# Two-layer decoder: convolution, gated recurrence, cross-attention, feed-forward, RMS norms

A Trainium2 kernel in raw Bass for eight cores, and a series of changes to it. Each change is traced through the code, then its result is given.

The program is first recorded as a list of ops, each with an engine, a function and declared `reads` and `writes` tokens; `emit` then issues each engine's ops in list order, with the waits in `op.waits` before the op and a semaphore increment after it where one is wanted. Activations stay in SBUF as `xT` (residual, fp32), `hT` (normalised, bf16) and `aT` (mixer output), in tiles of 512 tokens, so 4 tiles for 2048 tokens. Weights stream through four slots that `take`, `free` and `refill` rotate. Matmuls fill eight PSUM banks, which `nps` hands out from a ring or a stage names directly. In `xa_stage` a loop over `k` runs scores, normalisation, transposition and the output product at staggered lags, reusing `aT` for `Mh` and `VW` and the `F` tiles for `PT` and `Ex[0]`; norms of last tiles are parked in `pending` and recorded later by `flush`.

## The inputs

The reference program's inputs, by name, type and shape, before any split over the cores:

~~~text
x: float32 [16, 2048, 1024]
mem: float32 [16, 256, 1024]
norm_mix: float32 [2, 1024]
conv_w_in: float32 [1, 1024, 3072]
conv_w: float32 [1, 3, 1024]
conv_w_out: float32 [1, 1024, 1024]
hgrn_w_in: float32 [1, 1024, 4096]
hgrn_w_out: float32 [1, 1024, 1024]
hgrn_norm: float32 [1, 1024]
hgrn_lb: float32 [2, 1024]
norm_xattn: float32 [2, 1024]
norm_mem: float32 [2, 1024]
xattn_w_q: float32 [2, 1024, 1024]
xattn_w_kv: float32 [2, 1024, 2048]
xattn_w_o: float32 [2, 1024, 1024]
norm_ffn: float32 [2, 1024]
ffn_w_in: float32 [2, 1024, 5632]
ffn_w_out: float32 [2, 2816, 1024]
final_norm: float32 [1024]
~~~

## The kernel

This version passes the check below. Parts that the changes do not touch are left out, as marked.

~~~python
import numpy as np
from contextlib import ExitStack
import concourse.bass as bass
import concourse.mybir as mybir
from concourse.bass_utils import run_bass_kernel_spmd
F32 = mybir.dt.float32
BF16 = mybir.dt.bfloat16
ALU = mybir.AluOpType
AF = mybir.ActivationFunctionType
D = 1024
DFF = 2816
MEM = 256
EPS = 1e-6
NSLOT = 4
EPOCH = 4096
ENGINES = ("pe", "act", "dve", "pool", "sp")
class Op:
    __slots__ = ("eng", "fn", "reads", "writes", "dma", "idx", "waits", "signal", "count", "semkey")
    def __init__(self, eng, fn, reads, writes, dma):
        self.eng = eng
        self.fn = fn
        self.reads = tuple(reads)
        self.writes = tuple(writes)
        self.dma = dma
        self.waits = {}
        self.signal = False
        self.count = 0
        self.semkey = None
class Prog:
    def __init__(self):
        self.ops = []
    def add(self, eng, fn, reads=(), writes=(), dma=None):
        op = Op(eng, fn, reads, writes, dma)
        op.idx = len(self.ops)
        self.ops.append(op)
        return op
    def pe(self, fn, reads=(), writes=()):
        return self.add("pe", fn, reads, writes)
    def act(self, fn, reads=(), writes=()):
        return self.add("act", fn, reads, writes)
    def dve(self, fn, reads=(), writes=()):
        return self.add("dve", fn, reads, writes)
    def pool(self, fn, reads=(), writes=()):
        return self.add("pool", fn, reads, writes)
    def dma(self, q, stream, fn, reads=(), writes=()):
        return self.add(q, fn, reads, writes, dma=stream)
# ... lines 47 to 119 left out
    def emit(self, sems, block, final_waits=()):
        per = {e: [o for o in self.ops if o.eng == e] for e in ENGINES}
        def run(name):
            def body(eng):
                for op in per[name]:
                    for k, v in op.waits.items():
                        eng.wait_ge(sems[k], v)
                    ins = op.fn(eng)
                    if op.signal:
                        ins.then_inc(sems[op.semkey], 16 if op.dma is not None else 1)
                if name == "sp":
                    for k, v in final_waits:
                        eng.wait_ge(sems[k], v)
            return body
# ... lines 134 to 138 left out
FFN_GROUPS = ((0, 8), (8, 8), (16, 6))
# ... lines 140 to 175 left out
def all_pieces():
    res = []
    for l in range(2):
        res.append(layer_pieces(l))
    return res
# ... lines 181 to 195 left out
def _fm(v):
    return np.asarray(v, np.float32).reshape(8, 128).T
CST_COLS = {}
def pack_consts(inputs):
    cols = []
    off = [0]
    def put(name, arr):
        CST_COLS[name] = (off[0], arr.shape[1])
        off[0] += arr.shape[1]
        cols.append(arr)
# ... lines 206 to 211 left out
    put("gn", _fm(inputs["hgrn_norm"][0]))
    for jj in range(3):
        put("cw%d" % jj, _fm(inputs["conv_w"][0][jj]))
    for jj in range(2):
        put("lb%d" % jj, _fm(inputs["hgrn_lb"][jj]))
    return np.ascontiguousarray(np.concatenate(cols, axis=1))
def const_tables():
    s = np.arange(128)
    tri = (s[:, None] <= s[None, :]).astype(np.float32)
    ident = np.eye(128, dtype=np.float32)
    return np.ascontiguousarray(np.concatenate([ident, tri], axis=1))
def build_program(S, NSEQ, nsub=6, final=True):
    NT = S // 512
    NL = S // 128
# ... lines 226 to 232 left out
    xd = nc.dram_tensor("xT", [NSEQ, D, S], F32, kind="ExternalInput").ap()
    md = nc.dram_tensor("memT", [NSEQ, D, MEM], F32, kind="ExternalInput").ap()
    wpd = nc.dram_tensor("wp", [npieces, 128, 8 * 512], F32, kind="ExternalInput").ap()
    cstd = nc.dram_tensor("cst", [128, ncst], F32, kind="ExternalInput").ap()
    ctabd = nc.dram_tensor("ctab", [128, 256], F32, kind="ExternalInput").ap()
    od = nc.dram_tensor("outT", [NSEQ, D, S], F32, kind="ExternalOutput").ap()
    P = Prog()
    es = ExitStack()
    sb = lambda name, shape, dt: es.enter_context(nc.sbuf_tensor(name, shape, dt))
    xT = sb("xT_sb", [128, 8, S], F32)
    hT = sb("hT_sb", [128, 8, S], BF16)
    aT = sb("aT_sb", [128, 8, S], BF16)
    slots = [sb("slot%d" % i, [128, 8, 512], BF16) for i in range(NSLOT)]
    NF, NB = 11, 12
    big = sb("F_sb", [128, NF, 512], F32)
# ... lines 248 to 275 left out
    psb = [es.enter_context(nc.psum_tensor("ps%d" % i, [128, 512], F32)) for i in range(8)]
    ps_state = {"n": 0}
    ps_state["ring"] = list(range(8))
    def nps():
        r = ps_state["ring"]
        b = r[ps_state["n"] % len(r)]
        ps_state["n"] += 1
        return b
    def cc(name, c=None):
        o, n = CST_COLS[name]
        if c is None:
            return cst[:, o:o + n]
        return cst[:, o + c:o + c + 1]
# ... lines 289 to 303 left out
    def xtok(c, tt):
        return ("x", c, tt)
    def htok(tt):
        return ("h", tt)
    def atok(c, tt):
        return ("a", c, tt)
    def norm_squares(src_fn, N, reads, btmps, cs):
        for c in cs:
            bi = btmps[c % len(btmps)]
            P.act(lambda e, c=c, bi=bi: e.activation(out=Bp[bi][:, 0:N], in_=src_fn(c), func=AF.Square),
                  reads=[reads(c)], writes=[("B", bi)])
    def norm_sums(pb, N, btmps, cs):
        for c in cs:
            bi = btmps[c % len(btmps)]
            P.pe(lambda e, c=c, bi=bi: e.matmul(psb[pb][:, 0:N], lhsT=onesb[:], rhs=Bp[bi][:, 0:N],
                                                start=(c == 0), stop=(c == 7)),
                 reads=[("B", bi), "onesb"], writes=[("ps", pb)])
    def norm_root(N, ftmp, pb):
        P.act(lambda e: e.activation(out=Fp[ftmp][:, 0:N], in_=psb[pb][:, 0:N], func=AF.Ln,
                                     bias=EPS, scale=1.0 / D),
              reads=[("ps", pb)], writes=[("F", ftmp)])
        P.act(lambda e: e.activation(out=Fp[ftmp][:, 0:N], in_=Fp[ftmp][:, 0:N], func=AF.Exp, scale=-0.5),
              reads=[("F", ftmp)], writes=[("F", ftmp)])
    def norm_apply(src_fn, g_name, N, reads, out_fn, out_writes, ftmp, cs):
        for c in cs:
            P.dve(lambda e, c=c: e.scalar_tensor_tensor(out=out_fn(c), in0=src_fn(c), scalar=cc(g_name, c),
                                                        in1=Fp[ftmp][:, 0:N], op0=ALU.mult, op1=ALU.mult),
                  reads=[reads(c), ("F", ftmp), "cst"], writes=[out_writes(c)])
    def norm_scale(src_fn, g_name, N, reads, out_fn, out_writes, ftmp, pb):
        norm_root(N, ftmp, pb)
        norm_apply(src_fn, g_name, N, reads, out_fn, out_writes, ftmp, range(8))
    def norm_tile(src_fn, g_name, N, reads, out_fn, out_writes, ftmp, btmps):
        pb = nps()
        n = len(btmps)
        for c0 in range(0, 8, n):
            cs = range(c0, min(8, c0 + n))
            norm_squares(src_fn, N, reads, btmps, cs)
            norm_sums(pb, N, btmps, cs)
        norm_scale(src_fn, g_name, N, reads, out_fn, out_writes, ftmp, pb)
    pending = []
    def flush():
        while pending:
            pending.pop(0)()
    def norm_late(src_fn, g_name, N, reads, out_fn, out_writes, ftmp, after=None):
        btmps = list(range(8))
        norm_squares(src_fn, N, reads, btmps, range(8))
        def rest():
            pb = nps()
            norm_sums(pb, N, btmps, range(8))
            norm_scale(src_fn, g_name, N, reads, out_fn, out_writes, ftmp, pb)
            if after is not None:
                after()
        pending.append(rest)
    def out_stage(slot, stok, info, after_tile=None):
        _, p, nkc = info
        for tt in range(NT):
            ts = slice(tt * 512, (tt + 1) * 512)
            for mo in range(4):
                pb = nps()
                ca = p * 4 + mo
                for kc in range(nkc):
                    P.pe(lambda e, kc=kc, mo=mo, pb=pb, ts=ts: e.matmul(
                        psb[pb][:], lhsT=slot[:, kc, mo * 128:(mo + 1) * 128], rhs=aT[:, kc, ts],
                        start=(kc == 0), stop=(kc == nkc - 1)),
                        reads=[stok, atok(kc, tt)], writes=[("ps", pb)])
                P.dve(lambda e, ca=ca, pb=pb, ts=ts: e.tensor_tensor(out=xT[:, ca, ts], in0=psb[pb][:],
                                                                     in1=xT[:, ca, ts], op=ALU.add),
                      reads=[("ps", pb), xtok(ca, tt)], writes=[xtok(ca, tt)])
            if after_tile is not None:
                after_tile(tt)
    def norm_args(g_name, tt):
        ts = slice(tt * 512, (tt + 1) * 512)
        return (lambda c: xT[:, c, ts], g_name, 512, lambda c: xtok(c, tt), lambda c: hT[:, c, ts], lambda c: htok(tt))
    def norm_one(g_name, tt, late=None):
        args = norm_args(g_name, tt)
        if late is None:
            norm_tile(*args, ftmp=9 + tt % 2, btmps=list(range(8)))
        else:
            norm_late(*args, ftmp=late)
    def lagged(g_name, late):
        def hook(tt):
            if tt >= 1:
                norm_one(g_name, tt - 1)
            if tt == NT - 1:
                norm_one(g_name, tt, late)
        return hook
    vstate = {"n": 0}
    def conv_in(slot, stok, m, tts):
        for tt in tts:
            ts = slice(tt * 512, (tt + 1) * 512)
# ... lines 394 to 396 left out
            if tt == 0:
                P.pool(lambda e, vb=vb: e.memset(vb[:, 0:2], 0.0), writes=[vtk])
            else:
                P.pool(lambda e, vb=vb: e.tensor_copy(out=vb[:, 0:2], in_=car[:, m, :]), reads=[("car", m)], writes=[vtk])
            pbs = []
            for sec in range(3):
                pb = nps()
                pbs.append(pb)
                for kc in range(8):
                    P.pe(lambda e, kc=kc, sec=sec, pb=pb, ts=ts: e.matmul(
                        psb[pb][:], lhsT=slot[:, kc, sec * 128:(sec + 1) * 128], rhs=hT[:, kc, ts],
                        start=(kc == 0), stop=(kc == 7)),
                        reads=[stok, htok(tt)], writes=[("ps", pb)])
            pgb, pgc, pu = pbs
            fu, fz = 2 + (tt % 2), 4 + (tt % 2)
# ... lines 412 to 419 left out
            P.act(lambda e, vb=vb, fz=fz, m=m: e.activation(out=Fp[fz], in_=vb[:, 2:514], func=AF.Copy,
                                                            scale=cc("cw2", m)),
                  reads=[vtk, "cst"], writes=[("F", fz)])
            P.dve(lambda e, vb=vb, fz=fz, m=m: e.scalar_tensor_tensor(out=Fp[fz], in0=vb[:, 1:513],
# ... lines 424 to 430 left out
            P.dve(lambda e, pgb=pgb, fz=fz, m=m, ts=ts: e.tensor_tensor(out=aT[:, m, ts], in0=psb[pgb][:],
                                                                        in1=Fp[fz], op=ALU.mult),
                  reads=[("ps", pgb), ("F", fz)], writes=[atok(m, tt)])
    def conv_stage(take, free, after):
        held = [take() for _ in range(4)]
        k = 0
        for tts in ((0, 1), (2,), (3,)):
            for m in range(4):
                for tt in tts:
                    conv_in(*held[m], m, (tt,))
                    if k in after:
                        after[k]()
                    k += 1
                if tts == (3,):
                    free()
        for m in range(4, 8):
            conv_in(*take(), m, range(NT))
            free()
    def ffn_in(slot, stok, lc0):
        for tt in range(NT):
            if tt == 1:
                flush()
            ts = slice(tt * 512, (tt + 1) * 512)
            for l2 in range(2):
                pa, pbk = nps(), nps()
                for (pb, co) in ((pa, l2 * 128), (pbk, 256 + l2 * 128)):
                    for kc in range(8):
                        P.pe(lambda e, kc=kc, pb=pb, co=co, ts=ts: e.matmul(
                            psb[pb][:], lhsT=slot[:, kc, co:co + 128], rhs=hT[:, kc, ts],
                            start=(kc == 0), stop=(kc == 7)),
                            reads=[stok, htok(tt)], writes=[("ps", pb)])
                fs = 6 + ((2 * tt + l2) % 2)
                lc = lc0 + l2
# ... lines 464 to 468 left out
    def bfview(ap, n):
        return ap.rearrange("p a b -> p (a b)").bitcast(BF16).rearrange("p (c t) -> p c t", c=n)
    memf = big[:, 0:4, :].rearrange("p a (b t) -> p (a b) t", b=2)
    memn = bfview(big[:, 4:6, :], 8)
    kT = bfview(big[:, 6:8, :], 8)
    vT = bsm[:, 8:12, :].rearrange("p a (b t) -> p (a b) t", b=2)
    Mh = aT[:, 0:4, :].rearrange("p a (b t) -> p (a b) t", b=2)
    VW = aT[:, 4:8, :].rearrange("p a (b t) -> p (a b) t", b=2)
    PT = [bfview(big[:, 4 * i:4 * i + 4, :], 8) for i in range(2)]
    PT_tok = [[("F", 4 * i + j) for j in range(4)] for i in range(2)]
    Ex = [big[:, 8:10, :].rearrange("p a b -> p (a b)"),
          gqk[:, 0:2, :].rearrange("p a b -> p (a b)")[:, 0:2048].bitcast(F32)]
    Ex_tok = [[("F", 8), ("F", 9)], [("gq", 0), ("gq", 1)]]
    Pn = [gqk[:, 2 + i, 0:1024] for i in range(2)]
    def m_tok(c):
        return [atok(c // 2, 2 * (c % 2)), atok(c // 2, 2 * (c % 2) + 1)]
    def w_tok(j):
        return m_tok(8 + j)
    def xa_mem(seq):
        mv = md[seq].rearrange("(c p) t -> p c t", p=128)
        P.dma("sp", "mem", lambda e: e.dma_start(out=memf, in_=mv), writes=[("F", i) for i in range(4)])
    def xa_memnorm(l):
        norm_tile(lambda c: memf[:, c, :], "g_mem%d" % l, MEM, lambda c: ("F", c // 2),
                  lambda c: memn[:, c, :], lambda c: ("F", 4 + c // 4), ftmp=8, btmps=[8, 9, 10, 11])
    def copy_out(k, out, src, scale, reads, writes):
        if k % 2 == 0:
            P.act(lambda e: e.activation(out=out, in_=src, func=AF.Copy, scale=scale), reads=reads, writes=writes)
        elif scale == 1.0:
            P.dve(lambda e: e.tensor_copy(out=out, in_=src), reads=reads, writes=writes)
        else:
            P.dve(lambda e: e.tensor_scalar(out=out, in0=src, scalar1=scale, scalar2=None, op0=ALU.mult),
                  reads=reads, writes=writes)
    def xa_chan(slot, stok, p, dst, dtok, scale):
        for jj in range(2):
            pb = nps()
            for k2 in range(2):
                j = jj * 2 + k2
                for kc in range(8):
                    P.pe(lambda e, kc=kc, j=j, k2=k2, pb=pb: e.matmul(
                        psb[pb][:, k2 * 256:(k2 + 1) * 256], lhsT=slot[:, kc, j * 128:(j + 1) * 128], rhs=memn[:, kc, :],
                        start=(kc == 0 and k2 == 0), stop=(kc == 7 and k2 == 1)),
                        reads=[stok, ("F", 4), ("F", 5)], writes=[("ps", pb)])
            d0 = p * 4 + jj * 2
            copy_out(jj, dst[:, d0:d0 + 2, :].rearrange("p a b -> p (a b)"), psb[pb][:], scale, [("ps", pb)], dtok(d0))
    def xa_fold(slot, stok, p):
        for cq in range(4):
            c = p * 4 + cq
            for hp in range(2):
                pb = nps()
                for h2 in range(2):
                    h = hp * 2 + h2
                    for dd in range(2):
                        P.pe(lambda e, h=h, h2=h2, dd=dd, pb=pb, cq=cq: e.matmul(
                            psb[pb][:, h2 * 256:(h2 + 1) * 256], lhsT=slot[:, 2 * h + dd, cq * 128:(cq + 1) * 128],
                            rhs=kT[:, 2 * h + dd, :], start=(h2 == 0 and dd == 0), stop=(h2 == 1 and dd == 1)),
                            reads=[stok, ("F", 6), ("F", 7)], writes=[("ps", pb)])
                copy_out(hp, Mh[:, c, hp * 512:(hp + 1) * 512], psb[pb][:], 1.0, [("ps", pb)], m_tok(c))
    def xa_vw(slot, stok, p):
        for j in range(8):
            h, mc = j // 2, j % 2
            pb = nps()
            for dd in range(2):
                P.pe(lambda e, dd=dd, pb=pb, h=h, mc=mc: e.matmul(
                    psb[pb][:], lhsT=vT[:, 2 * h + dd, mc * 128:(mc + 1) * 128], rhs=slot[:, 2 * h + dd, :],
                    start=(dd == 0), stop=(dd == 1)),
                    reads=[stok, ("B", 8 + h)], writes=[("ps", pb)])
            copy_out(j, VW[:, j, p * 512:(p + 1) * 512], psb[pb][:], 1.0, [("ps", pb)], w_tok(j))
    def xa_stage(take, free, g_next):
        S_BANKS, T_BANKS, O_BANKS = [0, 1, 2, 3], [4, 5], [6, 7]
        ps_state["ring"] = list(range(8))
        scale = 1.0 / 16.0
        for p in range(2):
            xa_chan(*take(), p, kT, lambda d0: [("F", 6 + d0 // 4)], scale)
            free()
        for p in range(2):
            xa_fold(*take(), p)
            free()
            if p == 0:
                flush()
        NS = 4 * NT
        nout = {"n": 0}
        def scores(k):
            e_i = k % 2
            tt = k // 4
            tk = slice(k * 128, (k + 1) * 128)
            for hp in range(2):
                pb = S_BANKS[2 * e_i + hp]
                for c in range(8):
                    P.pe(lambda e, c=c, hp=hp, pb=pb: e.matmul(
                        psb[pb][:], lhsT=hT[:, c, tk], rhs=Mh[:, c, hp * 512:(hp + 1) * 512],
                        start=(c == 0), stop=(c == 7)),
                        reads=[htok(tt)] + m_tok(c), writes=[("ps", pb)])
            for hp in range(2):
                pb = S_BANKS[2 * e_i + hp]
                P.dve(lambda e, hp=hp, pb=pb: e.tensor_reduce(
                    out=xmx[e_i][:, 2 * hp:2 * hp + 2], in_=psb[pb][:].rearrange("p (h t) -> p h t", h=2),
                    axis=mybir.AxisListType.X, op=ALU.max, negate=True),
                    reads=[("ps", pb)], writes=[("xmx", e_i, hp)])
                for h2 in range(2):
                    h = 2 * hp + h2
                    P.act(lambda e, h=h, h2=h2, pb=pb: e.activation(
                        out=Ex[e_i][:, h * 256:(h + 1) * 256], in_=psb[pb][:, h2 * 256:(h2 + 1) * 256], func=AF.Exp,
                        bias=xmx[e_i][:, h:h + 1], scale=1.0, accum_out=xden[e_i][:, h:h + 1]),
                        reads=[("ps", pb), ("xmx", e_i, hp)], writes=Ex_tok[e_i] + [("xden", e_i)])
        def normalise(k):
            e_i = k % 2
            P.dve(lambda e: e.reciprocal(out=xden[e_i][:], in_=xden[e_i][:]), reads=[("xden", e_i)],
                  writes=[("xden", e_i)])
            rb = xden[e_i][:].unsqueeze(2).to_broadcast([128, 4, 256])
            P.pool(lambda e: e.tensor_tensor(out=Pn[e_i].rearrange("p (h t) -> p h t", h=4),
                                             in0=Ex[e_i].rearrange("p (h t) -> p h t", h=4), in1=rb, op=ALU.mult),
                   reads=Ex_tok[e_i] + [("xden", e_i)], writes=[("gk", e_i)])
        def turn(k):
            e_i, tt, s_ = k % 2, k // 4, k % 4
            pb = T_BANKS[k % 2]
            pv = psb[pb][:].bitcast(BF16)
            for j in range(8):
                P.pe(lambda e, j=j: e.transpose(pv[:, j * 128:(j + 1) * 128], Pn[e_i][:, j * 128:(j + 1) * 128], identb[:]),
                     reads=[("gk", e_i), "identb"], writes=[("ps", pb)])
            P.act(lambda e: e.activation(out=PT[tt % 2][:, :, s_ * 128:(s_ + 1) * 128],
                                         in_=pv[:, 0:1024].rearrange("p (j t) -> p j t", j=8), func=AF.Copy),
                  reads=[("ps", pb)], writes=PT_tok[tt % 2])
        def emit_out(tt, q):
            ts = slice(tt * 512, (tt + 1) * 512)
            for ca in (2 * q, 2 * q + 1):
                pb = O_BANKS[nout["n"] % 2]
                nout["n"] += 1
                for j in range(8):
                    P.pe(lambda e, j=j, ca=ca, pb=pb: e.matmul(
                        psb[pb][:], lhsT=VW[:, j, ca * 128:(ca + 1) * 128], rhs=PT[tt % 2][:, j, :],
                        start=(j == 0), stop=(j == 7)),
                        reads=PT_tok[tt % 2] + w_tok(j), writes=[("ps", pb)])
                P.dve(lambda e, ca=ca, pb=pb: e.tensor_tensor(out=xT[:, ca, ts], in0=psb[pb][:], in1=xT[:, ca, ts],
                                                              op=ALU.add),
                      reads=[("ps", pb), xtok(ca, tt)], writes=[xtok(ca, tt)])
            a = norm_args(g_next, tt)
            norm_squares(a[0], 512, a[3], list(range(8)), (2 * q, 2 * q + 1))
        LAG = 2
        for k in range(NS + LAG + 4):
            if k < NS:
                scores(k)
            if 2 <= k < 6:
                ps_state["ring"] = O_BANKS
                if k < 4:
                    xa_chan(*take(), k - 2, vT, lambda d0: [("B", 8 + d0 // 2)], 1.0)
                else:
                    xa_vw(*take(), k - 4)
                free()
            n = k - 4 - LAG
            m = n - 4
            if m >= 0:
                tt = m // 4
                a = norm_args(g_next, tt)
                if m % 4 == 0:
                    pb = T_BANKS[k % 2] if k >= NS + LAG else T_BANKS[(k + 1) % 2]
                    norm_sums(pb, 512, list(range(8)), range(8))
                    norm_root(512, 10, pb)
                norm_apply(*a, 10, (2 * (m % 4), 2 * (m % 4) + 1))
            if n >= 0:
                emit_out(n // 4, n % 4)
            if LAG - 1 <= k < NS + LAG - 1:
                normalise(k - LAG + 1)
            if LAG <= k < NS + LAG:
                turn(k - LAG)
        ps_state["ring"] = list(range(8))
        def rest():
            a = norm_args(g_next, NT - 1)
            pb = nps()
            norm_sums(pb, 512, list(range(8)), range(8))
            norm_scale(*a, 9, pb)
        pending.append(rest)
    def gla_stage(take, free):
        ps_state["ring"] = [0, 1, 2]
        for i in range(2):
            P.dve(lambda e, i=i: e.memset(gat[i], 0.0), writes=[("B", 8 + i)])
        XF = bsm[:, 10:12, :].rearrange("p a b -> p (a b)").bitcast(F32)
        TH = ((0, 1), (2, 3))
        LB, EM = (4, 5), (6, 7)
        SQ = ((8, 9), (10, 11))
# ... lines 648 to 650 left out
        def F(i):
            return XF if i == 11 else big[:, i, :]
        def ft(*ix):
            out = []
            for i in ix:
                out.extend([("B", 10), ("B", 11)] if i == 11 else [("F", i)])
            return out
        def pss():
            b = 3 + small["n"] % 2
            small["n"] += 1
            return b
        def pair(ix):
            return big[:, ix[0]:ix[0] + 2, :]
        def heads(ap):
            return ap.rearrange("p (h t) -> p h t", h=2)
        def fm_block(u, s, col):
            p, tt = units[u]
            slot, stk = wts[p][s]
            ts = slice(tt * 512, (tt + 1) * 512)
            pb = nps()
            for kc in range(8):
                P.pe(lambda e, kc=kc: e.matmul(psb[pb][:], lhsT=slot[:, kc, col:col + 128], rhs=hT[:, kc, ts],
                                               start=(kc == 0), stop=(kc == 7)),
                     reads=[stk, htok(tt)], writes=[("ps", pb)])
            return pb
        fbank = {}
        def d_f(u, h):
            fbank[h] = fm_block(u, 0, 256 + h * 128)
        def e_f(u, h):
            t, pb = TH[u % 2][h], fbank[h]
            P.act(lambda e: e.activation(out=F(t), in_=psb[pb][:], func=AF.Tanh, scale=0.5),
                  reads=[("ps", pb)], writes=ft(t))
        def d_q(u, h):
            t = SQ[u % 2][h]
            pb = fm_block(u, 0, h * 128)
            P.act(lambda e: e.activation(out=F(t), in_=psb[pb][:], func=AF.Silu),
                  reads=[("ps", pb)], writes=ft(t))
        def d_og(u, h):
            p, tt = units[u]
            ca = 2 * p + h
            pb = fm_block(u, 1, 256 + h * 128)
            P.act(lambda e: e.activation(out=aT[:, ca, tt * 512:(tt + 1) * 512], in_=psb[pb][:], func=AF.Silu),
                  reads=[("ps", pb)], writes=[atok(ca, tt)])
        def d_i(u, i):
            p, tt = units[u]
            par = u % 2
            slot, stk = wts[p][1]
            pb = nps()
            for t2 in range(2):
                tk = slice(tt * 512 + (2 * i + t2) * 128, tt * 512 + (2 * i + t2 + 1) * 128)
                for kc in range(8):
                    P.pe(lambda e, kc=kc, t2=t2, tk=tk: e.matmul(
                        psb[pb][:, t2 * 256:(t2 + 1) * 256], lhsT=hT[:, kc, tk], rhs=slot[:, kc, 0:256],
                        start=(kc == 0 and t2 == 0), stop=(kc == 7 and t2 == 1)),
                        reads=[stk, htok(tt)], writes=[("ps", pb)])
            P.dve(lambda e: e.tensor_copy(out=gv[par][:, i, :], in_=psb[pb][:]),
                  reads=[("ps", pb)], writes=[("B", 2 + 2 * par + i)])
        def logs(u):
            p, tt = units[u]
            for h in range(2):
                hd = 2 * p + h
                P.act(lambda e, h=h, hd=hd: e.activation(out=F(LB[h]), in_=F(TH[u % 2][h]), func=AF.Ln,
                                                         scale=half[:, hd:hd + 1], bias=hbias[:, hd:hd + 1]),
                      reads=ft(TH[u % 2][h]) + ["half", "hbias"], writes=ft(LB[h]))
        def scan(u, h):
            P.dve(lambda e: e.tensor_tensor_scan(out=F(LB[h]), data0=F(LB[h]),
                                                 data1=zcol[:, 0:1].to_broadcast([128, 512]), initial=0.0,
                                                 op0=ALU.add, op1=ALU.add),
                  reads=ft(LB[h]) + ["zcol"], writes=ft(LB[h]))
        def centre(u):
# ... lines 721 to 728 left out
            if tt > 0:
                P.pool(lambda e: e.tensor_tensor(out=gdm[g][:, :, 0], in0=gbm[g][:, :, 0], in1=gcar[:], op=ALU.add),
                      reads=[("gbm", g), "gcar"], writes=[("gdm", g)])
            else:
                P.pool(lambda e: e.memset(gdm[g][:, :, 0], 0.0), writes=[("gdm", g)])
            P.pool(lambda e: e.tensor_tensor(out=gcar[:], in0=lb[:, :, 511], in1=gbm[g][:, :, 3], op=ALU.subtract),
                  reads=ft(*LB) + [("gbm", g)], writes=["gcar"])
        def shift(u):
            g = u % 3
            lb = pair(LB)
            bb = gbm[g][:].rearrange("p h c -> p (h c)").unsqueeze(2).to_broadcast([128, 8, 128])
            lbv = lb.rearrange("p h (c t) -> p (h c) t", c=4)
            P.pool(lambda e: e.tensor_tensor(out=lbv, in0=lbv, in1=bb, op=ALU.subtract),
                   reads=ft(*LB) + [("gbm", g)], writes=ft(*LB))
        def powers(u):
            p, tt = units[u]
            par, g = u % 2, u % 3
            P.act(lambda e: e.activation(out=pair(EM), in_=pair(LB), func=AF.Exp, scale=-1.0),
                  reads=ft(*LB), writes=ft(*EM))
            P.dve(lambda e: e.scalar_tensor_tensor(out=gk[par], in0=pair(TH[par]), scalar=1.0, in1=pair(EM),
                                                   op0=ALU.subtract, op1=ALU.mult),
                  reads=ft(*(TH[par] + EM)), writes=[("gk", par)])
            P.act(lambda e: e.activation(out=pair(LB), in_=pair(LB), func=AF.Exp), reads=ft(*LB), writes=ft(*LB))
            P.act(lambda e: e.activation(out=gdm[g][:], in_=gdm[g][:], func=AF.Exp),
                  reads=[("gdm", g)], writes=[("gdm", g)])
        def queries(u):
            p, tt = units[u]
            par = u % 2
            for h in range(2):
                hd = 2 * p + h
                P.dve(lambda e, h=h, hd=hd: e.scalar_tensor_tensor(out=gq[par][:, h, :], in0=F(SQ[par][h]),
                                                                   scalar=nhalf[:, hd:hd + 1], in1=F(LB[h]),
                                                                   op0=ALU.mult, op1=ALU.mult),
                      reads=ft(SQ[par][h], LB[h]) + ["nhalf"], writes=[("gq", par)])
        def decay(u, c):
            g = u % 3
            dd = gdm[g][:, :, c].unsqueeze(2).to_broadcast([128, 2, 128])
            P.dve(lambda e: e.tensor_tensor(out=heads(gTb[:, c, :]), in0=heads(gU[:]), in1=dd, op=ALU.mult),
                  reads=["gU", ("gdm", g)], writes=[("gTb", c)])
            P.pool(lambda e: e.tensor_tensor(out=heads(gT[:]), in0=heads(gU[:]), in1=dd, op=ALU.mult),
                   reads=["gU", ("gdm", g)], writes=["gT"])
        obank = {}
        def gain(u, c):
            o, pb = (c % 2) * 256, obank[c // 2]
            P.dve(lambda e: e.tensor_tensor(out=gU[:], in0=psb[pb][:, o:o + 256], in1=gT[:], op=ALU.add),
                  reads=[("ps", pb), "gT"], writes=["gU"])
# ... lines 775 to 838 left out
        def square(i):
            P.act(lambda e: e.activation(out=Bp[i], in_=psb[6 + i][:], func=AF.Square),
                  reads=[("ps", 6 + i)], writes=[("B", i)])
        ssb = {}
        def sumsq(i):
            ssb[i] = pq = pss()
            P.pe(lambda e: e.matmul(psb[pq][:], lhsT=onesb[:], rhs=Bp[i], start=True, stop=True),
                 reads=[("B", i), "onesb"], writes=[("ps", pq)])
        def close(u, i):
            p, tt = units[u]
            r, pq = EM[i], ssb[i]
            P.act(lambda e: e.activation(out=F(r), in_=psb[pq][:], func=AF.Ln, bias=EPS, scale=1.0 / 128.0),
                  reads=[("ps", pq)], writes=ft(r))
            P.act(lambda e: e.activation(out=F(r), in_=F(r), func=AF.Exp, scale=-0.5), reads=ft(r), writes=ft(r))
            tk = slice(tt * 512 + i * 256, tt * 512 + (i + 1) * 256)
            P.pool(lambda e: e.tensor_tensor(out=heads(F(r)), in0=aT[:, 2 * p:2 * p + 2, tk], in1=heads(F(r)), op=ALU.mult),
                   reads=[atok(2 * p, tt), atok(2 * p + 1, tt)] + ft(r), writes=ft(r))
        def finish(u, i):
            p, tt = units[u]
            r = EM[i]
            tk = slice(tt * 512 + i * 256, tt * 512 + (i + 1) * 256)
            for h in range(2):
                P.dve(lambda e, h=h: e.scalar_tensor_tensor(out=aT[:, 2 * p + h, tk],
                                                            in0=psb[6 + i][:, h * 256:(h + 1) * 256],
                                                            scalar=cc("gn", 2 * p + h),
                                                            in1=F(r)[:, h * 256:(h + 1) * 256],
                                                            op0=ALU.mult, op1=ALU.mult),
                      reads=[("ps", 6 + i), "cst"] + ft(r), writes=[atok(2 * p + h, tt)])
        def start_state(u):
            if units[u][1] == 0:
                P.dve(lambda e: e.memset(gT[:], 0.0), writes=["gT"])
            else:
                decay(u, 0)
        NU = len(units)
        def period(n):
            def at(k):
                return k if 0 <= k < NU else None
            b, m, d, e = at(n - 1), at(n), at(n + 1), at(n + 2)
            if m is not None:
# ... lines 878 to 891 left out
            if e is not None:
                p1 = units[e][0]
                if p1 not in wts:
                    if wts:
                        free(2)
                    wts[p1] = (take(), take())
                d_f(e, 0)
            if m is not None:
# ... lines 900 to 907 left out
            if n == -2:
                flush()
            if b is not None:
                sumsq(1)
# ... lines 912 to 952 left out
        for n in range(-2, NU + 1):
            period(n)
        free(2)
        ps_state["ring"] = list(range(8))
    steps = []
    outs = []
    pidx0 = [0, len(pcs[0])]
    SUBOF = {"conv_in": 0, "gla": 0, "xa": 1, "ffn_in": 2}
# ... lines 961 to 965 left out
    def load_tile(seq, tt, reads=()):
        ts = slice(tt * 512, (tt + 1) * 512)
        P.dma("sp", "xin%d" % tt, lambda e: e.dma_start(out=xT[:, :, ts], in_=xv[seq][:, :, ts]),
              reads=list(reads), writes=[xtok(c, tt) for c in range(8)])
    def load_early(seq, tt):
        ts = slice(tt * 512, (tt + 1) * 512)
        P.dma("sp", "xe%d" % tt, lambda e: e.dma_start(out=xe[tt], in_=xv[seq][:, :, ts]), writes=xe_all[tt])
    def norm_early(tt):
        ts = slice(tt * 512, (tt + 1) * 512)
        norm_tile(lambda c: xe[tt][:, c, :], "g_mix0", 512, xe_tok[tt], lambda c: hT[:, c, ts], lambda c: htok(tt),
                  ftmp=tt % 2, btmps=list(range(8)))
    def load_first(seq):
        for c in range(8):
            P.dma("sp", "xc%d" % c, lambda e, c=c: e.dma_start(out=xT[:, c, 0:512], in_=xd[seq, c * 128:(c + 1) * 128, 0:512]),
                  writes=[xtok(c, 0)])
        load_tile(seq, 1)
        refill(reads=[xtok(0, 1)])
        for tt in range(2, NT):
            load_tile(seq, tt, reads=[("slot", 3)])
        for tt in range(2):
            norm_one("g_mix0", tt)
    for seq in range(NSEQ):
        if seq == 0:
            steps.append((None, lambda s, t: load_first(0)))
        def fin_args(tt):
            ts = slice(tt * 512, (tt + 1) * 512)
            return (lambda c: xT[:, c, ts], "g_fin", 512, lambda c: xtok(c, tt), lambda c: xT[:, c, ts],
                    lambda c: xtok(c, tt))
        def store(tt, seq=seq):
            ts = slice(tt * 512, (tt + 1) * 512)
            outs.append(P.dma("sp", "out%d" % tt, lambda e: e.dma_start(out=ov[seq][:, :, ts], in_=xT[:, :, ts]),
                              reads=[xtok(c, tt) for c in range(8)], writes=[("out", seq, tt)]))
        def fin_hook(tt, seq=seq, store=store, fin_args=fin_args):
            if tt == 0 and seq + 1 < NSEQ:
                norm_early(1)
            if tt >= 1:
                norm_tile(*fin_args(tt - 1), ftmp=tt % 2, btmps=list(range(8)))
                store(tt - 1)
            if tt == NT - 1:
                if seq + 1 < NSEQ:
                    def after():
                        store(tt)
                        for t2 in (2, 3, 0, 1):
                            load_tile(seq + 1, t2)
                    norm_late(*fin_args(tt), ftmp=10, after=after)
                else:
                    norm_tile(*fin_args(tt), ftmp=0, btmps=list(range(8)))
                    store(tt)
        def early_hook(tt):
            if tt == NT - 1:
                norm_early(0)
        subs = []
        for l in range(2):
            for j, (kind, info, _) in enumerate(pcs[l]):
                sub = SUBOF.get(kind)
                if kind == "out":
                    sub = {"conv": 0, "hgrn": 0, "xa": 1, "ffn": 2}[info[0]]
                gsub = l * 3 + sub
                if gsub >= nsub:
                    continue
                if not subs or subs[-1][0] != gsub:
                    subs.append((gsub, l, sub, []))
                subs[-1][3].append((pidx0[l] + j, kind, info))
        def gname_of(k):
            _, l, sub, _ = subs[k]
            return ["g_mix%d", "g_xa%d", "g_ffn%d"][sub] % l
        for k, (gsub, l, sub, plist) in enumerate(subs):
            last_sub = (k == len(subs) - 1)
            gpieces = []
            for ip, (pi, kind, info) in enumerate(plist):
                last = (ip == len(plist) - 1)
                if kind == "conv_in":
                    gpieces.append(pi)
                    if len(gpieces) == 8:
                        after = {0: flush, 5: (lambda: norm_one("g_mix0", 2)), 9: (lambda: norm_one("g_mix0", 3))}
                        steps.append((tuple(gpieces), lambda take, free, after=after: conv_stage(take, free, after)))
                elif kind == "out":
                    hook = None
                    if last and last_sub:
                        hook = fin_hook
                    elif last:
                        g = gname_of(k + 1)
                        hook = lagged(g, 9 if sub == 0 else 7)
                    elif sub == 0:
                        steps.append((None, lambda s, t, seq=seq: xa_mem(seq)))
                        def hook(tt, l=l):
                            if tt == NT - 1:
                                xa_memnorm(l)
                    elif last_sub and ip == len(plist) - 2 and seq + 1 < NSEQ:
                        hook = early_hook
                    steps.append((pi, lambda s, t, info=info, hook=hook: out_stage(s, t, info, hook)))
                elif kind == "ffn_in":
                    steps.append((pi, lambda s, t, lc0=info: ffn_in(s, t, lc0)))
                    if last_sub and ip + 1 < len(plist) and plist[ip + 1][1] == "out" and ip == len(plist) - 3 and seq + 1 < NSEQ:
                        steps.append((None, lambda s, t, seq=seq: (load_early(seq + 1, 0), load_early(seq + 1, 1))))
                elif kind == "xa":
                    gpieces.append(pi)
                    if len(gpieces) == 8:
                        steps.append((tuple(gpieces), lambda take, free, g=gname_of(k + 1): xa_stage(take, free, g)))
                elif kind == "gla":
                    gpieces.append(pi)
                    if len(gpieces) == 8:
                        steps.append((tuple(gpieces), gla_stage))
    order = []
    for st in steps:
        if st[0] is None:
            continue
        order.extend(st[0] if isinstance(st[0], tuple) else (st[0],))
    feed = {"issued": 0, "taken": 0, "freed": 0}
    def refill(reads=(), limit=None):
        while feed["issued"] < len(order) and feed["issued"] < (feed["freed"] + NSLOT if limit is None else limit):
            k = feed["issued"]
            pi, slot = order[k], slots[k % NSLOT]
            P.dma("pool", "w%d" % (k % NSLOT), lambda e, pi=pi, slot=slot: e.dma_start(
                out=slot[:].rearrange("p a b -> p (a b)"), in_=wpd[pi]), reads=list(reads), writes=[("slot", k % NSLOT)])
            feed["issued"] += 1
    def take():
        k = feed["taken"]
        feed["taken"] += 1
        return slots[k % NSLOT], ("slot", k % NSLOT)
    def free(n=1):
        feed["freed"] += n
        refill()
    refill(limit=1)
    for st in steps:
        if st[0] is None:
            st[1](None, None)
        elif isinstance(st[0], tuple):
            st[1](take, free)
        else:
            st[1](*take())
            free()
    P.analyze(force_signal=outs)
    sems = {k: es.enter_context(nc.semaphore("s_" + "_".join(str(x) for x in k))) for k in P.semkeys}
# ... lines 1100 to 1104 left out
_CACHE = {}
def kernel(**inputs):
    inputs = {k: np.asarray(v) for k, v in inputs.items()}
    x = inputs["x"]
    B, S, _ = x.shape
# ... lines 1110 to 1127 left out
~~~

## The check

Each version is built for the chip and then run in the instruction-level simulator with its race detector on. The run must end, and the outputs must be finite and agree with the reference within bounds. A version can fail by a data race (a PSUM bank conflict among them), a semaphore race, a deadlock, NaN or inf, wrong values, a read of memory that it has not written, or a refusal by the build. The simulator fills memory that was never written with NaN and refuses most reads of bytes that still belong to an earlier tile.

## Change 1, to the kernel above

~~~diff
--- before.py
+++ after.py
@@ -522,7 +522,7 @@
                             psb[pb][:, h2 * 256:(h2 + 1) * 256], lhsT=slot[:, 2 * h + dd, cq * 128:(cq + 1) * 128],
                             rhs=kT[:, 2 * h + dd, :], start=(h2 == 0 and dd == 0), stop=(h2 == 1 and dd == 1)),
                             reads=[stok, ("F", 6), ("F", 7)], writes=[("ps", pb)])
-                copy_out(hp, Mh[:, c, hp * 512:(hp + 1) * 512], psb[pb][:], 1.0, [("ps", pb)], m_tok(c))
+                copy_out(0, Mh[:, c, hp * 512:(hp + 1) * 512], psb[pb][:], 1.0, [("ps", pb)], m_tok(c))
     def xa_vw(slot, stok, p):
         for j in range(8):
             h, mc = j // 2, j % 2
~~~

The change passes 0 instead of `hp` to `copy_out` in `xa_fold`, so both halves of each `Mh` row are copied out of PSUM by the scalar engine. Two things are to be checked: whether each `psb[pb]` is refilled only after its activation copy has read it, and whether both `Mh` halves under `m_tok(c)` are written before the matmuls in `scores` read them.

With a first argument of 0, `copy_out` takes its `P.act` branch with `func=AF.Copy` and a scale of 1.0. That op declares reads `[("ps", pb)]` and writes `m_tok(c)`, the lists handed in by `xa_fold`. The ring is `list(range(8))`, so a bank number comes back after eight `nps()` calls, and the matmul that refills it declares `writes=[("ps", pb)]`. The refill meets a declared read of its own bank, and ScalarE may read PSUM, so the bank is kept until its copy has read it.

`Mh` row `c` lies on `aT` chunk `c // 2`, over the 1024 columns of the two tiles that `m_tok(c)` names. The `hp` = 0 copy fills the first 512 columns and the `hp` = 1 copy the other 512, both declaring both tokens. They now sit on one queue in that order, and the PSUM page of the Trainium skill calls ScalarE's queue a strict FIFO. Every matmul in `scores` declares `reads=[htok(tt)] + m_tok(c)` and is recorded after both `xa_fold` pieces, so it finds both halves written.

Verdict: it passes the check.

Result: the version passed the check.

## Change 2, to the kernel above

This one passes the check and is taken as given; a later change starts from it.

~~~diff
--- before.py
+++ after.py
@@ -341,9 +341,10 @@
             norm_sums(pb, N, btmps, cs)
         norm_scale(src_fn, g_name, N, reads, out_fn, out_writes, ftmp, pb)
     pending = []
-    def flush():
-        while pending:
+    def flush(n=None):
+        while pending and n != 0:
             pending.pop(0)()
+            n = None if n is None else n - 1
     def norm_late(src_fn, g_name, N, reads, out_fn, out_writes, ftmp, after=None):
         btmps = list(range(8))
         norm_squares(src_fn, N, reads, btmps, range(8))
~~~

## Change 3, on top of change 2

~~~diff
--- before.py
+++ after.py
@@ -499,7 +499,7 @@
         else:
             P.dve(lambda e: e.tensor_scalar(out=out, in0=src, scalar1=scale, scalar2=None, op0=ALU.mult),
                   reads=reads, writes=writes)
-    def xa_chan(slot, stok, p, dst, dtok, scale):
+    def xa_chan(slot, stok, p, dst, dtok, scale, alt):
         for jj in range(2):
             pb = nps()
             for k2 in range(2):
@@ -510,7 +510,7 @@
                         start=(kc == 0 and k2 == 0), stop=(kc == 7 and k2 == 1)),
                         reads=[stok, ("F", 4), ("F", 5)], writes=[("ps", pb)])
             d0 = p * 4 + jj * 2
-            copy_out(jj, dst[:, d0:d0 + 2, :].rearrange("p a b -> p (a b)"), psb[pb][:], scale, [("ps", pb)], dtok(d0))
+            copy_out(jj * alt, dst[:, d0:d0 + 2, :].rearrange("p a b -> p (a b)"), psb[pb][:], scale, [("ps", pb)], dtok(d0))
     def xa_fold(slot, stok, p):
         for cq in range(4):
             c = p * 4 + cq
@@ -523,7 +523,7 @@
                             psb[pb][:, h2 * 256:(h2 + 1) * 256], lhsT=slot[:, 2 * h + dd, cq * 128:(cq + 1) * 128],
                             rhs=kT[:, 2 * h + dd, :], start=(h2 == 0 and dd == 0), stop=(h2 == 1 and dd == 1)),
                             reads=[stok, ("F", 6), ("F", 7)], writes=[("ps", pb)])
-                copy_out(hp, Mh[:, c, hp * 512:(hp + 1) * 512], psb[pb][:], 1.0, [("ps", pb)], m_tok(c))
+                copy_out(0, Mh[:, c, hp * 512:(hp + 1) * 512], psb[pb][:], 1.0, [("ps", pb)], m_tok(c))
     def xa_vw(slot, stok, p):
         for j in range(8):
             h, mc = j // 2, j % 2
@@ -534,21 +534,21 @@
                     start=(dd == 0), stop=(dd == 1)),
                     reads=[stok, ("B", 8 + h)], writes=[("ps", pb)])
             copy_out(j, VW[:, j, p * 512:(p + 1) * 512], psb[pb][:], 1.0, [("ps", pb)], w_tok(j))
+            if j % 2 == 1:
+                yield
     def xa_stage(take, free, g_next):
         S_BANKS, T_BANKS, O_BANKS = [0, 1, 2, 3], [4, 5], [6, 7]
         ps_state["ring"] = list(range(8))
         scale = 1.0 / 16.0
         for p in range(2):
-            xa_chan(*take(), p, kT, lambda d0: [("F", 6 + d0 // 4)], scale)
+            xa_chan(*take(), p, kT, lambda d0: [("F", 6 + d0 // 4)], scale, 0)
             free()
         for p in range(2):
             xa_fold(*take(), p)
             free()
-            if p == 0:
-                flush()
         NS = 4 * NT
         nout = {"n": 0}
-        def scores(k):
+        def scores(k, between=None):
             e_i = k % 2
             tt = k // 4
             tk = slice(k * 128, (k + 1) * 128)
@@ -559,6 +559,8 @@
                         psb[pb][:], lhsT=hT[:, c, tk], rhs=Mh[:, c, hp * 512:(hp + 1) * 512],
                         start=(c == 0), stop=(c == 7)),
                         reads=[htok(tt)] + m_tok(c), writes=[("ps", pb)])
+                    if between is not None and c % 4 == 3:
+                        next(between)
             for hp in range(2):
                 pb = S_BANKS[2 * e_i + hp]
                 P.dve(lambda e, hp=hp, pb=pb: e.tensor_reduce(
@@ -607,13 +609,17 @@
         LAG = 2
         for k in range(NS + LAG + 4):
             if k < NS:
-                scores(k)
-            if 2 <= k < 6:
                 ps_state["ring"] = O_BANKS
-                if k < 4:
-                    xa_chan(*take(), k - 2, vT, lambda d0: [("B", 8 + d0 // 2)], 1.0)
-                else:
-                    xa_vw(*take(), k - 4)
+                vw = xa_vw(*take(), k - 4) if 4 <= k < 6 else None
+                scores(k, vw)
+                if vw is not None:
+                    free()
+            if 1 <= k < 6:
+                ps_state["ring"] = T_BANKS
+                flush(1)
+            if 2 <= k < 4:
+                ps_state["ring"] = O_BANKS
+                xa_chan(*take(), k - 2, vT, lambda d0: [("B", 8 + d0 // 2)], 1.0, 1)
                 free()
             n = k - 4 - LAG
             m = n - 4
@@ -1046,7 +1052,7 @@
                         hook = fin_hook
                     elif last:
                         g = gname_of(k + 1)
-                        hook = lagged(g, 9 if sub == 0 else 7)
+                        hook = lagged(g, 10 if sub == 0 else 7)
                     elif sub == 0:
                         steps.append((None, lambda s, t, seq=seq: xa_mem(seq)))
                         def hook(tt, l=l):
~~~

The change interleaves `xa_vw`, now a generator, with `scores`, moves the `pending` norm into the `k` loop on `T_BANKS`, and sends some copies to the scalar engine. Two things are to be checked: whether the `next(between)` calls emit all of `xa_vw` before `emit_out` reads `VW`, and whether the deferred norm writes the last `hT` tile before `scores` reads it.

`xa_vw` yields after `j` = 1, 3, 5 and 7. `scores` calls `next(between)` at `c` = 3 and 7 for each of two `hp`, four calls in all. The first records `j` = 0 and 1, the fourth `j` = 6 and 7 and stops at the last `yield`, so none runs off the end. The two pieces go out at `k` = 4 and 5, after `vT` at `k` = 2 and 3, and `free()` follows each. `emit_out` starts at `n` = 0, which is `k` = 6. The generator draws banks 6 and 7, while open score groups sit in 0 to 3; the PSUM page lets a group's first matmul clear bits only in its own bank.

`lagged` leaves one `rest` in `pending`, and `flush(1)` at `k` = 1 runs it whole. `scores` reads `htok(3)` first at `k` = 12. The squares in `B` 0 to 7 are next written by `emit_out` at `k` = 6. The root goes to `Fp[10]`, outside `Ex[0]` (F 8 and 9), which `normalise(0)` has still to read, and outside `PT` (F 0 to 7). The copies moved to `P.act` keep their tokens.

Verdict: it passes the check.

Result: the version passed the check.

## Change 4, on top of change 1

~~~diff
--- before.py
+++ after.py
@@ -533,6 +533,8 @@
                     start=(dd == 0), stop=(dd == 1)),
                     reads=[stok, ("B", 8 + h)], writes=[("ps", pb)])
             copy_out(j, VW[:, j, p * 512:(p + 1) * 512], psb[pb][:], 1.0, [("ps", pb)], w_tok(j))
+            if j % 2 == 1:
+                yield
     def xa_stage(take, free, g_next):
         S_BANKS, T_BANKS, O_BANKS = [0, 1, 2, 3], [4, 5], [6, 7]
         ps_state["ring"] = list(range(8))
~~~

The change adds a `yield` after every second `j` in `xa_vw`, which makes that function a generator. Two things are to be checked: whether the call to `xa_vw` in `xa_stage` runs its whole body, so that `VW` is written before `emit_out` reads it, and whether each slot it takes is refilled only after the matmuls that read it.

`xa_stage` calls `xa_vw(*take(), k - 4)` at `k` = 4 and 5 as a bare statement and keeps nothing of what it returns. With `yield` in the body, that call only builds a generator object; no line of the body runs until `next` is called on it, and no line does so. None of the 16 rounds of `nps()`, matmuls and `copy_out` into `VW` is recorded.

The slots do not break. `take()` is evaluated as an argument and `free()` follows, so the counts in `feed` advance; no matmul reads these two pieces, so there is none for a refill to overtake.

The break is in `VW`, a view of `aT[:, 4:8, :]`. In layer 0 those bytes keep what `conv_in` stored through `out=aT[:, m, ts]` for `m` = 4 to 7. From `k` = 6 `emit_out` multiplies all eight `VW[:, j, ...]` blocks by `PT` and adds the result into `xT`. The bytes were written and no wait hangs on a missing op, so the program ends; but mixer activations stand in for the products of `vT` and the slot's weights, and `xT` carries that error to the output.

Verdict: it gives wrong values.

Result: the version gave wrong values.

~~~text
output 0 (16, 2048, 1024): relative error 2.409e-01 (under 2e-2 is asked for); farthest at (15, 1221, 601): 5.074946880340576 for 1.424889087677002
~~~
